# A change to a kernel

A Trainium2 kernel in raw Bass. Each change is traced through the code before it is run; then its result is given, and at the end why.

## The inputs

From the reference program:

~~~python
D_MODEL = 1024
BATCH = 1
SEQ = 512
DEPTH = 2
D_MIX = D_MODEL
N_DIRS = 2
DN_HEADS = 4
DN_DK = 128
DN_DV = 128
DN_KEY = DN_HEADS * DN_DK
DN_VAL = DN_HEADS * DN_DV
DN_CONV = 5
DN_CHUNK = 64
HY_WIDTH = D_MIX - DN_VAL
HY_ORDER = 2
HY_SHORT = 3
HY_EMB = 33
HY_FILTER_HIDDEN = 64
HY_DIRS = 2
HY_FAST_DECAY_PCT = 0.3
HY_SLOW_DECAY_PCT = 1.5
HY_DECAY_TARGET = 1e-2
D_FF = 2816
RMS_EPS = 1e-6
_O_Q = DN_KEY
_O_K = 2 * DN_KEY
_O_V = _O_K + DN_VAL
_O_Z = _O_V + DN_VAL
_O_B = _O_Z + N_DIRS * DN_HEADS
_O_A = _O_B + N_DIRS * DN_HEADS
D_IN = _O_A + 3 * HY_WIDTH
IN_SPLITS = (_O_Q, _O_K, _O_V, _O_Z, _O_B, _O_A)
N_MIXERS = 2
N_ATTN_LAYERS = (DEPTH + 1) // 2
N_POOL_LAYERS = DEPTH // 2
GRID_W = 64
EPS = 1e-6
HEAD_DIM = 64
N_HEADS = D_MODEL // HEAD_DIM
N_KV_HEADS = 4
GQA_GROUP = N_HEADS // N_KV_HEADS
Q_BLOCK = 128
ROPE_THETA = 10000.0
ROPE_PAIRS = HEAD_DIM // 4
QKV_DIM = (N_HEADS + 2 * N_KV_HEADS) * HEAD_DIM
POOL_WINDOWS = (2, 4, 8, 16)
MEM_LEN = 256
def setup_inputs(seed=0):
    out = dict(first_inputs(seed))
    for name, value in second_inputs(seed + 1).items():
        if name != "x":
            out[name + "_2"] = value
    return out
def setup_inputs(seed=0):
    import zlib
    import numpy as np
    out = dict(_drawn_inputs(seed))
    spreads = {}
    factors = {'ffn1_norm': 2.858,
     'dn_norm': 4.247,
     'hy_f_freq': 7.313,
     'hy_norm': 2.939,
     'ffn2_norm': 4.752,
     'attn_norm_2': 5.619,
     'attn_q_gain_2': 8.0,
     'attn_k_gain_2': 8.0,
     'xattn_norm_2': 7.494,
     'mem_norm_2': 5.213,
     'ffn_conv_b_2': 8.218,
     'pool_norm_2': 2.741,
     'pool_scale_2': 2.694,
     'ffn_norm_2': 3.156}
    for name, (base, spread) in spreads.items():
        noise = np.random.default_rng([zlib.crc32(name.encode()), seed]).standard_normal(out[name].shape)
        drawn = base * np.exp(spread * noise) if base else spread * noise
        out[name] = __import__('jax').numpy.asarray(drawn.astype(out[name].dtype))
    for name, factor in factors.items():
        out[name] = (out[name] * factor).astype(out[name].dtype)
    return out
~~~

## The kernel

This version passes the check below. Parts that the changes do not touch are left out, as marked.

~~~python
import math
from contextlib import ExitStack, contextmanager
import numpy as np
import concourse.bass as bass
from concourse import mybir
F32 = mybir.dt.float32
F32R = mybir.dt.float32r
ACT = mybir.ActivationFunctionType
ALU = mybir.AluOpType
AXIS = mybir.AxisListType
P = 128
T = 512
# ... lines 13 to 15 left out
TT = T // P
D_FF = 2816
NF = D_FF // P
HEADS = 4
DIRS = 2
DN_CONV = 5
# ... lines 22 to 24 left out
HY_CONV = 3
EMB = 33
HID = 64
EPS = 1e-6
A_HEADS, A_KV, A_DIM = 16, 4, 64
MEM = 256
MT = MEM // P
X_HEADS, X_DIM = 4, 256
POOL_WINDOWS = (2, 4, 8, 16)
C_FFN1, C_MIX, C_FFN2 = 0, 8, 16
C_DNCONV = 24
C_HYCONV = C_DNCONV + 12 * DN_CONV
C_HYBIAS = C_HYCONV + 12 * HY_CONV
# ... lines 38 to 45 left out
class Group:
    pass
# ... lines 48 to 51 left out
        self.steps = {}
# ... lines 53 to 58 left out
    def sem(self, what):
        if what not in self.made:
            self.made[what] = self.ctx.enter_context(self.nc.semaphore(f"{self.name}_{what}"))
        return self.made[what]
    def sb(self, name, shape, dtype=F32):
        return self.ctx.enter_context(self.nc.sbuf_tensor(f"{self.name}_{name}", shape, dtype))
# ... lines 65 to 78 left out
    def sem(self, what):
        return self.stage.sem(self.prefix + what)
class Steps:
    def __init__(self, eng, sem):
        self.eng, self.sem, self.count, self.base = eng, sem, 0, 0
    def then_wait(self, ins):
        ins.then_inc(self.sem, 1)
        self.count += 1
        self.eng.wait_ge(self.sem, self.base + self.count)
    @contextmanager
    def loop(self, i, turns, per_turn):
        before, self.base, self.count = self.base + self.count, self.base + self.count + i * per_turn, 0
        yield
        assert self.count == per_turn, self.count
        self.base, self.count = before + turns * per_turn, 0
def over_heads(ap, n):
    return ap.unsqueeze(2).broadcast_to([P, ap.shape[1], n])
def for_heads(ap, heads=HEADS):
    return ap.unsqueeze(1).broadcast_to([P, heads, ap.shape[1]])
# ... lines 98 to 107 left out
    def load(self, sp, S, turns=None):
# ... lines 109 to 119 left out
    def loads(self, sp, S, src, first, turns, base, width=UNIT):
# ... lines 121 to 125 left out
    def split_act(self, act, nc, S, slot, turn, width=UNIT):
# ... lines 127 to 132 left out
    def split_dve(self, dve, nc, S, slot, turn, width=UNIT):
# ... lines 134 to 139 left out
def norm_pe(pe, nc, m, S, ready=None, ssq=None):
# ... lines 141 to 144 left out
        last = nc.tensor.matmul(m.bank[7][:, t:t + 1], ssq[:, t * P:(t + 1) * P], m.inv_d[:, 0:1],
                                start=True, stop=True)
    last.then_inc(S.sem("mean_square"), 1)
    pe.wait_ge(S.sem("rinv_diag"), 1)
    last = nc.tensor.matmul(m.bank[6][:, :], m.ones[:, :], m.diag[:, :, :], start=True, stop=True)
    last.then_inc(S.sem("rinv_spread"), 1)
def norm_act(act, nc, m, S, dst=None, ring=None):
# ... lines 152 to 155 left out
    nc.scalar.activation(m.rms[:, 0:TT], m.bank[7][:, 0:TT], ACT.Sqrt, bias=m.eps[:, 0:1]).then_inc(S.sem("rms"), 1)
# ... lines 157 to 161 left out
def refine_rsqrt(nc, steps, y, root, square, tmp, eps=EPS):
    steps.then_wait(nc.vector.reciprocal(y, root))
    steps.then_wait(nc.vector.tensor_tensor(tmp, y, y, ALU.mult))
    steps.then_wait(nc.vector.scalar_tensor_tensor(tmp, square, eps, tmp, op0=ALU.add, op1=ALU.mult))
    steps.then_wait(nc.vector.tensor_scalar(tmp, tmp, -0.5, 1.5, ALU.mult, ALU.add))
    steps.then_wait(nc.vector.tensor_tensor(y, y, tmp, ALU.mult))
def norm_dve(dve, nc, m, S, steps, column, src=None, dst=None, ssq=True, ring=None):
# ... lines 169 to 195 left out
def square_dve(nc, m, steps, d):
    steps.then_wait(nc.vector.tensor_tensor(m.sq[:, :], m.x[:, d, :], m.x[:, d, :], ALU.mult))
    steps.then_wait(nc.vector.tensor_tensor(m.ssq[:, :], m.ssq[:, :], m.sq[:, :], ALU.add))
def pair_pe(pe, nc, m, S, ring, i, base, x_tiles, waits=None, free="pair_free"):
# ... lines 200 to 212 left out
def free_banks(dve, S, free="pair_free"):
    for slot in range(2):
        dve.sem_inc(S.sem(f"{free}{slot}"), 1)
def residual_dve(dve, nc, m, S, steps, d, psum, scale, free=None, column=None):
    xd = m.x[:, d, :]
    last = nc.vector.scalar_tensor_tensor(xd, psum, scale if column is None else column(d), xd,
                                          op0=ALU.mult, op1=ALU.add)
# ... lines 220 to 225 left out
def project(nc, m, S, ring, w, first, x_tiles, scale, then):
# ... lines 227 to 233 left out
    def act(eng):
        for slot in range(2):
            ring.split_act(eng, nc, S, slot, FIRST)
        for i in range(turns - 1):
            for slot in range(2):
                eng.wait_ge(S.sem(f"w_used{slot}"), i + 1)
                ring.split_act(eng, nc, S, slot, i + 1)
# ... lines 241 to 244 left out
    def dve(eng, steps):
        for i in range(turns):
            for slot in range(2):
                for j in range(2):
                    eng.wait_ge(S.sem(f"w_used{slot}" if j else f"tile_done{slot}"), i + 1)
                    residual_dve(eng, nc, m, S, steps, 4 * i + 2 * slot + j, m.bank[2 * slot + j][:, :], scale,
                                 (S.sem(f"pair_free{slot}"), i + 2) if j else None)
                if i + 1 < turns:
                    ring.split_dve(eng, nc, S, slot, i + 1)
# ... lines 254 to 256 left out
def ffn(nc, m, early, name, w_pair, pair_first, w_down, down_first, norm_column, scale, conv_column=None,
# ... lines 258 to 261 left out
    with Stage(nc, name) as S:
# ... lines 263 to 295 left out
        def _(act):
            norm_act(act, nc, m, S, ring=ring)
            def turn(i, next_width):
                for slot in range(2):
                    act.wait_ge(S.sem(f"tile_done{slot}"), i + 1)
                    if conv_column is None:
                        nc.scalar.activation(gate_s[:, slot, :], m.bank[2 * slot][:, :], ACT.Silu)\
                            .then_inc(S.sem(f"gate_silu{slot}"), 1)
                    else:
                        for j in range(2):
                            if j == 1:
                                act.wait_ge(S.sem(f"w_used{slot}"), i + 1)
                            c = conv_column(2 * i + slot, j)
                            nc.scalar.activation(conv_s[:, j, :], m.bank[2 * slot + j][:, :], ACT.Identity,
                                                 scale=c(1), bias=c(3)).then_inc(S.sem(f"mid_tap{slot}{j}"), 1)
                        act.wait_ge(S.sem(f"gate_conv{slot}"), i + 1)
                        nc.scalar.activation(conv_s[:, 0, :], conv_s[:, 0, :], ACT.Silu)\
                            .then_inc(S.sem(f"gate_silu{slot}"), 1)
                    act.wait_ge(S.sem(f"act_made{slot}"), i + 1)
                    nc.scalar.activation(a_hi[:, 2 * i + slot, :], gate_s[:, slot, :], ACT.Copy)\
                        .then_inc(S.sem(f"act_hi{slot}"), 1)
                    act.wait_ge(S.sem(f"w_used{slot}"), i + 1)
                    ring.split_act(act, nc, S, slot, i + 1, next_width)
# ... lines 319 to 332 left out
            def turn(i, next_width):
                for slot in range(2):
                    if conv_column is None:
                        dve.wait_ge(S.sem(f"gate_silu{slot}"), i + 1)
                        dve.wait_ge(S.sem(f"w_used{slot}"), i + 1)
                        made = nc.vector.tensor_tensor(gate_s[:, slot, :], gate_s[:, slot, :],
                                                       m.bank[2 * slot + 1][:, :], ALU.mult)
                    else:
                        for j in range(2):
                            dve.wait_ge(S.sem(f"mid_tap{slot}{j}"), i + 1)
                            c, o, b = conv_column(2 * i + slot, j), conv_s[:, j, :], m.bank[2 * slot + j]
                            steps.then_wait(nc.vector.scalar_tensor_tensor(
                                o[:, 1:T], b[:, 0:T - 1], c(0), o[:, 1:T], op0=ALU.mult, op1=ALU.add))
                            last = nc.vector.scalar_tensor_tensor(
                                o[:, 0:T - 1], b[:, 1:T], c(2), o[:, 0:T - 1], op0=ALU.mult, op1=ALU.add)
                            if j == 0:
                                last.then_inc(S.sem(f"gate_conv{slot}"), 1)
                            else:
                                steps.then_wait(last)
                        dve.wait_ge(S.sem(f"gate_silu{slot}"), i + 1)
                        made = nc.vector.tensor_tensor(gate_s[:, slot, :], conv_s[:, 0, :], conv_s[:, 1, :], ALU.mult)
                    made.then_inc(S.sem(f"act_made{slot}"), 1)
                    dve.wait_ge(S.sem(f"act_hi{slot}"), i + 1)
                    nc.vector.tensor_tensor(a_lo[:, 2 * i + slot, :], gate_s[:, slot, :],
                                            a_hi[:, 2 * i + slot, :].bitcast(F32), ALU.subtract)\
                        .then_inc(S.sem(f"act_ready{slot}"), 1)
                    ring.split_dve(dve, nc, S, slot, i + 1, next_width)
# ... lines 360 to 377 left out
def rows_pe(pe, nc, S, ring, turn, banks, x_tile, tiles, waits=None):
# ... lines 379 to 393 left out
def attention(nc, m, io, early, then):
    scale = float(A_DIM) ** -0.5
    with ExitStack() as ctx:
        def sb(name, shape, dtype=F32):
            return ctx.enter_context(nc.sbuf_tensor("a_" + name, shape, dtype))
        rot = sb("rot", [P, TT, 24, A_DIM])
        v_tok = sb("v_tok", [P, TT, A_KV, 2, A_DIM])
        q_t = sb("q_t", [P, 8, T])
        k_t = sb("k_t", [P, A_KV, T])
        with Stage(nc, "qkv") as S:
# ... lines 404 to 411 left out
            stat = S.sb("stat", [P, 5, 8])
# ... lines 413 to 418 left out
            def _(pe):
# ... lines 420 to 429 left out
                for n in range(12):
                    t, part = n // 3, n % 3
                    pe.wait_ge(S.sem("row_out"), 9 + t)
                    if n >= 4:
                        pe.wait_ge(S.sem("moved"), n - 3)
# ... lines 435 to 441 left out
            def _(act):
                norm_act(act, nc, m, S, ring=ring)
                for c in range(3):
# ... lines 445 to 448 left out
                    for t in range(TT):
                        n = 4 * c + t
                        act.wait_ge(S.sem("rows1"), n + 1)
                        heads = 8 if c < 2 else 4
                        bank = m.bank[4 * (c % 2) + t]
                        if n >= 2:
                            act.wait_ge(S.sem("summed"), n - 1)
                        nc.scalar.activation(sqs[:, n % 2, 0:heads * A_DIM], bank[:, 0:heads * A_DIM], ACT.Square)\
                            .then_inc(S.sem("squared"), 1)
# ... lines 458 to 462 left out
                        act.wait_ge(S.sem("summed"), n + 1)
                        nc.scalar.activation(stat[:, 1, 0:heads], stat[:, 0, 0:heads], ACT.Sqrt, scale=1.0 / A_DIM,
                                             bias=m.eps[:, 0:1]).then_inc(S.sem("rooted"), 1)
                for n in range(12):
# ... lines 467 to 470 left out
                    nc.scalar.activation(dst, m.bank[n % 4][:, :].rearrange("p (j n) -> p j n", j=4), ACT.Copy)\
                        .then_inc(S.sem("moved"), 1)
            @S.block.vector
            def _(dve):
# ... lines 475 to 481 left out
                for c in range(3):
# ... lines 483 to 485 left out
                    for t in range(TT):
                        n = 4 * c + t
                        heads, qk = (8, 0) if c < 2 else (4, 1)
                        w = heads * A_DIM
                        bank = m.bank[4 * (c % 2) + t]
                        dve.wait_ge(S.sem("squared"), n + 1)
                        nc.vector.tensor_reduce(stat[:, 0, 0:heads],
                                                sqs[:, n % 2, 0:w].rearrange("p (h d) -> p h d", d=A_DIM),
                                                AXIS.X, ALU.add).then_inc(S.sem("summed"), 1)
                        dve.wait_ge(S.sem("rooted"), n + 1)
                        ms = stat[:, 3, 0:heads]
                        steps.then_wait(nc.vector.tensor_scalar(ms, stat[:, 0, 0:heads], 1.0 / A_DIM, None, ALU.mult))
# ... lines 498 to 525 left out
        with Stage(nc, "attn") as S:
# ... lines 527 to 529 left out
            N = A_HEADS * TT
# ... lines 531 to 579 left out
            def _(act):
                for n in range(N + 9):
                    if n < N:
# ... lines 583 to 585 left out
                        nc.scalar.activation(prob[:, n % 4, :], m.bank[n % 4][:, :], ACT.Exp,
                                             bias=ntop[:, n % 4:n % 4 + 1], scale=scale,
# ... lines 588 to 639 left out
def cross_attention(nc, m, io, i, early, then):
    scale = float(X_DIM) ** -0.5
    H_T = lambda k: (m.h_hi[:, k, :], m.h_lo[:, k, :])
    with ExitStack() as ctx:
        def sb(name, shape, dtype=F32):
            return ctx.enter_context(nc.sbuf_tensor(f"x{i}_{name}", shape, dtype))
        q_t = sb("q_t", [P, KD, T])
        k_t = sb("k_t", [P, KD, MEM])
        v_mem = sb("v_mem", [P, MT, D])
        with Stage(nc, f"xproj{i}") as S:
# ... lines 650 to 662 left out
            def _(pe):
# ... lines 664 to 669 left out
                for turn in range(2, 6):
                    keys = turn < 4
                    n = MEM if keys else T
                    for slot in range(2):
                        pe.wait_ge(S.sem(f"w_split{slot}"), turn + 1)
                        if turn > 2:
                            pe.wait_ge(S.sem(f"moved{slot}"), 2 * (turn - 2))
# ... lines 677 to 688 left out
            def _(act):
# ... lines 690 to 698 left out
                for turn in range(2, 6):
                    for slot in range(2):
                        for j in range(2):
# ... lines 702 to 704 left out
                            nc.scalar.activation(dst, m.bank[2 * slot + j][:, 0:n], ACT.Copy)\
                                .then_inc(S.sem(f"moved{slot}"), 1)
# ... lines 707 to 729 left out
        with Stage(nc, f"xattn{i}") as S:
# ... lines 731 to 771 left out
            def _(act):
                for h in range(X_HEADS):
                    for t in range(TT):
# ... lines 775 to 777 left out
                        nc.scalar.activation(prob[:, t, :], m.bank[t][:, 0:MEM], ACT.Exp, bias=ntop[:, t:t + 1],
                                             scale=scale, accum_out=total[:, t:t + 1])\
# ... lines 780 to 791 left out
            def _(dve):
                steps = Steps(dve, S.sem("dve_steps"))
                for h in range(X_HEADS):
                    for t in range(TT):
                        dve.wait_ge(S.sem("scores_done"), 4 * h + t + 1)
                        steps.then_wait(nc.vector.tensor_reduce(top[:, t:t + 1], m.bank[t][:, 0:MEM], AXIS.X, ALU.max))
# ... lines 798 to 893 left out
def mixer_in(nc, m, early, io, L, qkv_t, z_t, hy_t, gates):
    with Stage(nc, "mixin") as S:
# ... lines 896 to 927 left out
        def _(act):
# ... lines 929 to 937 left out
            with act.Fori(0, 3) as i:
                for slot in range(2):
                    for j in range(2):
                        tile = 4 * i + 2 * slot + j
                        wait_tile(slot, j, i)
                        nc.scalar.activation(mid[:, 2 * slot + j, :], m.bank[2 * slot + j][:, :], ACT.Copy,
                                             scale=m.cols[:, bass.ds(C_DNCONV + DN_CONV * tile + 2, 1)])\
# ... lines 945 to 958 left out
            def hyena_turn(i, more):
                for slot in range(2):
                    for j in range(2):
                        tile = 4 * i + 2 * slot + j
                        wait_tile(slot, j, i + 4)
                        nc.scalar.activation(hy_t[:, tile, :], m.bank[2 * slot + j][:, :], ACT.Identity,
                                             scale=m.cols[:, bass.ds(C_HYCONV + HY_CONV * tile + 1, 1)],
                                             bias=m.cols[:, bass.ds(C_HYBIAS + tile, 1)])\
# ... lines 967 to 1024 left out
def filters(nc, m, io, L, dft, spec):
    with Stage(nc, "filter") as S:
# ... lines 1027 to 1097 left out
        def _(dve):
            steps = Steps(dve, S.sem("dve_steps"))
            dve.wait_ge(S.sem("net_loaded"), 96)
            for n in range(3):
# ... lines 1102 to 1108 left out
                steps.then_wait(nc.vector.tensor_scalar(turns_, turns_, -MAGIC, None, ALU.add))
# ... lines 1110 to 1143 left out
def hyena(nc, m, hy_t, dft, spec):
    with Stage(nc, "hyena") as S:
        half = T // 2
        fold = S.sb("fold", [P, 2, 2, HY])
        gates = S.sb("gates", [P, ORDERS, TT, HY])
# ... lines 1149 to 1156 left out
        stat = S.sb("stat", [P, 4, TT])
# ... lines 1158 to 1213 left out
        def _(act):
# ... lines 1215 to 1225 left out
            for n, t in enumerate((0, 2, 1, 3)):
                act.wait_ge(S.sem("gated"), TT + n + 1)
                nc.scalar.activation(tmp[:, 2, :], z[:, t, :], ACT.Square, accum_out=stat[:, 0, t:t + 1])\
                    .then_inc(S.sem("summed"), 1)
                act.wait_ge(S.sem("summed"), n + 1)
            nc.scalar.activation(stat[:, 1, :], stat[:, 0, :], ACT.Sqrt, scale=1.0 / HY, bias=m.eps[:, 0:1])\
                .then_inc(S.sem("rooted"), 1)
# ... lines 1233 to 1236 left out
        def _(dve):
# ... lines 1238 to 1241 left out
            for o in range(ORDERS):
                for f in range(TT):
# ... lines 1244 to 1252 left out
                    nc.vector.tensor_tensor(prod[:, 0, f, :], tmp[:, 0, :], tmp[:, 1, :], ALU.add)
# ... lines 1254 to 1258 left out
                for t in range(2):
# ... lines 1260 to 1262 left out
                    for i, op in enumerate((ALU.add, ALU.subtract)):
# ... lines 1264 to 1271 left out
                    if o == 0:
                        for i, op in enumerate((ALU.add, ALU.subtract)):
# ... lines 1274 to 1276 left out
            dve.wait_ge(S.sem("rooted"), 1)
            steps.then_wait(nc.vector.tensor_scalar(stat[:, 3, :], stat[:, 0, :], 1.0 / HY, None, ALU.mult))
            refine_rsqrt(nc, steps, stat[:, 2, :], stat[:, 1, :], stat[:, 3, :], m.rtmp[:, 0:TT])
            for t in range(TT):
                nc.vector.tensor_scalar(z[:, t, :], z[:, t, :], stat[:, 2, t:t + 1], None, ALU.mult)\
                    .then_inc(S.sem("scaled"), 1)
            for c in range(HYT):
                dve.wait_ge(S.sem("turned"), c + 1)
                weight = m.cols[:, C_HYNORM + c:C_HYNORM + c + 1]
                nc.vector.tensor_scalar(tmp[:, c, 0:half], m.bank[c][:, 0:half], weight, None, ALU.mult)
                nc.vector.tensor_scalar(tmp[:, c, half:T], m.bank[c][:, half:T][:, ::-1], weight, None, ALU.mult)\
                    .then_inc(S.sem("weighted"), 1)
# ... lines 1289 to 1295 stand in the diff
        a, neg = gates.tmp[:, 0], gates.tmp[:, 1]
        dtb = m.cols[:, C_DTB:C_DTB + 8].unsqueeze(1).broadcast_to([P, TT, 8])
        steps.then_wait(nc.vector.tensor_tensor(a, gates.raw[:, :, 8:16], dtb, ALU.add))
        steps.then_wait(nc.vector.tensor_scalar(neg, a, -1.0, None, ALU.mult))
        nc.vector.tensor_tensor(gates.tmp[:, 2], a, neg, ALU.min).then_inc(S.sem("minus_abs"), 1)
        steps.then_wait(nc.vector.tensor_scalar(a, a, 0.0, None, ALU.max))
        dve.wait_ge(S.sem("log_part"), 1)
        steps.then_wait(nc.vector.tensor_tensor(a, a, gates.tmp[:, 3], ALU.add))
# ... lines 1304 to 1309 stand in the diff
        dve.wait_ge(S.sem("exp_sum"), 1)
        nc.vector.tensor_tensor(gates.beta_exp[:, :, :], gates.beta[:, :, :], gates.exp_sum[:, :, :], ALU.mult)
    @S.block.scalar
    def _(act):
        nc.scalar.activation(gates.beta[:, :, :], gates.raw[:, :, 0:8], ACT.Sigmoid).then_inc(S.sem("beta"), 1)
        act.wait_ge(S.sem("minus_abs"), 1)
        nc.scalar.activation(gates.tmp[:, 3], gates.tmp[:, 2], ACT.Exp).then_inc(S.sem("exp_part"), 1)
        nc.scalar.activation(gates.ea[:, :], m.cols[:, C_ALOG:C_ALOG + 8], ACT.Exp)
# ... lines 1318 to 1323 stand in the diff
            last = nc.scalar.activation(gates.sum[:, :, 4 * l:4 * l + 4],
                                        m.bank[0][:, 16 * l:16 * l + 16].rearrange("p (t n) -> p t n", t=TT), ACT.Copy)
# ... lines 1326 to 1328 left out
        nc.scalar.activation(gates.exp_last[:, :, :], gates.last[:, :, :], ACT.Exp)
        act.wait_ge(S.sem("to_end"), 1)
# ... lines 1331 to 1345 stand in the diff
        def lane_buffers(l):
            b = Group()
# ... lines 1348 to 1358 stand in the diff
            b.grow = b.x8_t = sb("grow_x8_t")
            b.near, b.far = sb("near"), sb("far")
            b.attn, b.q_decayed = sb("attn"), sb("q_decayed")
# ... lines 1362 to 1368 stand in the diff
        def heads(bank):
            return bank[:, :].rearrange("p (h n) -> p h n", h=HEADS)
        def chunk(l, n):
            return n if l == 0 else 3 - n
        def sem(what, l):
            return S.sem(f"{what}{l}")
        @S.block.gpsimd
        def _(pool):
            with pool.Fori(0, TT) as n:
                for l, b in enumerate(lanes):
                    nc.gpsimd.tensor_copy(b.into[:, :, :], qkv_t[:, :, bass.ds(chunk(l, n) * P, P)])\
                        .then_inc(sem("chunk_in", l), 1)
                for l, b in enumerate(lanes):
                    pool.wait_ge(sem("attn_raw", l), n + 1)
                    nc.gpsimd.tensor_tensor(b.attn[:, :, :], b.attn[:, :, :], for_heads(m.masks[:, l, 0, :]), ALU.mult)\
                        .then_inc(sem("attn", l), 1)
                    pool.wait_ge(sem("exponentials", l), n + 1)
# ... lines 1386 to 1392 stand in the diff
                for h in range(HEADS):
                    last = nc.tensor.matmul(bank[:, h * P:(h + 1) * P], lhs_t[:, h, :], rhs[:, h, :],
                                            start=True, stop=True)
                if stop_sem is not None:
                    last.then_inc(stop_sem, 1)
            def turn(bank, src, stop_sem=None, at=0):
                for h in range(HEADS):
                    last = nc.tensor.transpose(bank[:, h * P:(h + 1) * P], src[:, at + h, :], m.ident[:, :])
                if stop_sem is not None:
                    last.then_inc(stop_sem, 1)
            with pe.Fori(0, TT) as n:
                def wait(what, l):
# ... lines 1405 to 1424 stand in the diff
                    turn(b.bank[1], b.far, sem("xy", l))
                for l, b in enumerate(lanes):
                    wait("xy_moved", l)
                    wait("p1", l)
                    product(b.bank[0], b.near, b.x)
                    product(b.bank[1], b.x, b.near, sem("x2_done", l))
                for l, b in enumerate(lanes):
                    wait("x2_moved", l)
                    product(b.bank[0], b.x2_t, b.x2)
                    product(b.bank[1], b.x2, b.x2_t, sem("x4_done", l))
                    product(b.bank[2], b.x2_t, b.p[0], sem("p2_done", l))
                for l, b in enumerate(lanes):
                    wait("x4_moved", l)
                    product(b.bank[0], b.x4, b.x4_t, sem("x8_done", l))
                    wait("p2", l)
                    product(b.bank[2], b.x4_t, b.p[1], sem("p3_done", l))
                for l, b in enumerate(lanes):
                    wait("x8_moved", l)
                    wait("p3", l)
                    product(b.bank[2], b.x8_t, b.p[0], sem("p4_done", l))
                for l, b in enumerate(lanes):
                    wait("p4", l)
                    turn(b.bank[0], b.p[1], sem("p4_turned", l))
                for l, b in enumerate(lanes):
                    wait("p4_moved", l)
                    product(b.bank[0], b.x8_t, b.y)
                    product(b.bank[1], b.y, b.x8_t, sem("z_done", l))
                for l, b in enumerate(lanes):
                    wait("z_moved", l)
                    product(b.bank[0], b.x4_t, b.x4)
                    product(b.bank[1], b.x4, b.x4_t, sem("z2_done", l))
                    product(b.bank[2], b.x4_t, b.p[1], sem("r1_done", l))
                for l, b in enumerate(lanes):
                    wait("z2_moved", l)
                    product(b.bank[0], b.x2, b.x2_t, sem("z4_done", l))
                    wait("r1", l)
                    product(b.bank[2], b.x2_t, b.p[0], sem("r2_done", l))
                for l, b in enumerate(lanes):
                    wait("z4_moved", l)
                    wait("r2", l)
                    product(b.bank[2], b.x4_t, b.p[1], sem("r3_done", l))
                for l, b in enumerate(lanes):
                    wait("r3", l)
                    product(b.bank[0], b.p[0], b.v)
                    product(b.bank[1], b.k_beta, b.p[0], sem("uw_done", l))
                for l, b in enumerate(lanes):
                    wait("uw_moved", l)
                    product(b.bank[0], b.w_t, b.state, sem("ws_done", l))
                for l, b in enumerate(lanes):
                    wait("v_new", l)
                    wait("attn", l)
                    wait("q_decayed", l)
                    for h in range(HEADS):
                        o = b.bank[3][:, h * P:(h + 1) * P]
# ... lines 1479 to 1487 stand in the diff
                def wait(what, l):
# ... lines 1489 to 1506 stand in the diff
                    nc.scalar.activation(b.across[:, :, :], b.across[:, :, :], ACT.Exp)
                    nc.scalar.activation(b.grow[:, :, :], heads(b.bank[3]), ACT.Exp).then_inc(sem("exponentials", l), 1)
                for moved, done, moves in (
                        ("xy_moved", "xy", lambda b: ((b.x, 0), (b.y, 1))),
                        ("x2_moved", "x2_done", lambda b: ((b.x2, 0), (b.x2_t, 1))),
                        ("x4_moved", "x4_done", lambda b: ((b.x4, 0), (b.x4_t, 1))),
                        ("x8_moved", "x8_done", lambda b: ((b.x8_t, 0),)),
                        ("p4_moved", "p4_turned", lambda b: ((b.x8_t, 0),)),
                        ("z_moved", "z_done", lambda b: ((b.x4, 0), (b.x4_t, 1))),
                        ("z2_moved", "z2_done", lambda b: ((b.x2, 0), (b.x2_t, 1))),
                        ("z4_moved", "z4_done", lambda b: ((b.x4_t, 0),)),
                        ("uw_moved", "uw_done", lambda b: ((b.u, 0), (b.w_t, 1)))):
                    for l, b in enumerate(lanes):
# ... lines 1520 to 1526 stand in the diff
                        last.then_inc(sem(moved, l), 1)
        @S.block.vector
        def _(dve):
            steps = Steps(dve, S.sem("dve_steps"))
            for l, b in enumerate(lanes):
                steps.then_wait(nc.vector.memset(b.state[:, :, :], 0.0))
            with dve.Fori(0, TT) as n:
                def wait(what, l):
# ... lines 1535 to 1561 stand in the diff
                                                                over_heads(columns(gates.sum, l), P), ALU.subtract))
# ... lines 1563 to 1572 stand in the diff
                                                                over_heads(columns(gates.beta, l), P), ALU.mult))
                        wait("exponentials", l)
                        nc.vector.tensor_tensor(b.attn[:, :, :], heads(b.bank[1]), b.across[:, :, :], ALU.mult)\
                            .then_inc(sem("attn_raw", l), 1)
                        steps.then_wait(nc.vector.tensor_tensor(b.a[:, :, :], b.a[:, :, :], b.down[:, :, :], ALU.mult))
# ... lines 1578 to 1583 stand in the diff
                                                ALU.subtract).then_inc(sem("p1", l), 1)
                    for level, (what, sign) in enumerate((("p2", ALU.add), ("p3", ALU.add), ("p4", ALU.add),
                                                          ("r1", ALU.subtract), ("r2", ALU.add), ("r3", ALU.add))):
                        for l, b in enumerate(lanes):
                            wait(what + "_done", l)
                            nc.vector.tensor_tensor(b.p[(level + 1) % 2][:, :, :], b.p[level % 2][:, :, :],
                                                    heads(b.bank[2]), sign).then_inc(sem(what, l), 1)
                    for l, b in enumerate(lanes):
                        wait("ws_done", l)
                        nc.vector.tensor_tensor(b.v_new[:, :, :], b.u[:, :, :], heads(b.bank[0]), ALU.subtract)\
                            .then_inc(sem("v_new", l), 1)
                    for l, b in enumerate(lanes):
                        wait("o_done", l)
                        for h in range(HEADS):
                            last = nc.vector.scalar_tensor_tensor(
                                b.state[:, h, :], b.state[:, h, :], gates.exp_last[:, chunk(l, n), 4 * l + h:4 * l + h + 1],
                                b.bank[2][:, h * P:(h + 1) * P], op0=ALU.mult, op1=ALU.add)
                        last.then_inc(sem("state", l), 1)
                        nc.vector.tensor_copy(out[l][:, :, bass.ds(chunk(l, n) * P, P)], heads(b.bank[3]))\
                            .then_inc(sem("o_out", l), 1)
    with Stage(nc, "delta_out") as S:
        both = S.sb("both", [P, HEADS, T])
        sqs = S.sb("sqs", [P, HEADS, T])
# ... lines 1607 to 1610 left out
        def _(pe):
            for h in range(HEADS):
                pe.wait_ge(S.sem("squared"), h + 1)
                for t in range(TT):
                    c = h * TT + t
                    last = nc.tensor.matmul(m.bank[7][:, c:c + 1], sqs[:, h, t * P:(t + 1) * P], m.inv_d[:, 1:2],
                                            start=True, stop=True)
            last.then_inc(S.sem("mean_square"), 1)
            for h in range(HEADS):
                pe.wait_ge(S.sem("diag"), h + 1)
                nc.tensor.matmul(m.bank[h][:, :], m.ones[:, :], m.diag[:, :, :], start=True, stop=True)\
                    .then_inc(S.sem("spread"), 1)
        @S.block.scalar
        def _(act):
            for h in range(HEADS):
                act.wait_ge(S.sem("added"), h + 1)
                nc.scalar.activation(sqs[:, h, :], both[:, h, :], ACT.Square).then_inc(S.sem("squared"), 1)
            act.wait_ge(S.sem("mean_square"), 1)
            nc.scalar.activation(m.rms[:, :], m.bank[7][:, 0:16], ACT.Sqrt, bias=m.eps[:, 0:1])\
# ... lines 1630 to 1634 left out
        def _(dve):
# ... lines 1636 to 1641 left out
            for h in range(HEADS):
                if h:
                    dve.wait_ge(S.sem("spread"), h)
                nc.vector.tensor_tensor(m.diag[:, :, :], for_heads(m.ident[:, :], TT),
                                        over_heads(m.rinv[:, h * TT:(h + 1) * TT], P), ALU.mult)\
                    .then_inc(S.sem("diag"), 1)
# ... lines 1648 to 1658 left out
    def sb(name, shape, dtype=F32):
        return ctx.enter_context(nc.sbuf_tensor(name, shape, dtype))
# ... lines 1661 to 1666 left out
    m.sq = sb("sq", [P, T])
    m.diag = sb("diag", [P, TT, P])
    m.ident = sb("ident", [P, P])
    m.ones = sb("ones", [P, P])
    m.inv_d = sb("inv_d", [P, 4])
    m.masks = sb("masks", [P, DIRS, 3, P])
    m.eps = sb("eps", [P, 1])
# ... lines 1674 to 1679 left out
    m.bank = [ctx.enter_context(nc.psum_tensor(f"bank{b}", [P, T], F32)) for b in range(8)]
    return m
def begin(nc, m, io):
    with Stage(nc, "begin") as S:
        @S.block.sync
        def _(sp):
            sp.dma_start(m.x[:, :, :], io["x_t"]).then_inc(S.sem("x_loaded"), 16)
            sp.dma_start(m.ident[:, :], io["c_ident"]).then_inc(S.sem("consts"), 16)
# ... lines 1688 to 1713 left out
def final_norm(nc, m, name, which, out=None, then=None):
# ... lines 1715 to 1751 left out
def mixer(nc, m, io, L, early, out_early, then):
    with ExitStack() as ctx:
        def sb(name, shape):
            return ctx.enter_context(nc.sbuf_tensor("mix_" + name, shape, F32))
        gates = Group()
        gates.raw, gates.tmp, gates.ea = sb("raw", [P, TT, 16]), sb("tmp", [P, 4, TT, 8]), sb("ea", [P, 8])
        gates.g, gates.beta = sb("g", [P, TT, 8]), sb("beta", [P, TT, 8])
        gates.sum, gates.last, gates.to_end = sb("sum", [P, TT, 8]), sb("last", [P, TT, 8]), sb("to_end", [P, TT, 8])
        gates.exp_sum, gates.exp_last = sb("exp_sum", [P, TT, 8]), sb("exp_last", [P, TT, 8])
        gates.beta_exp = sb("beta_exp", [P, TT, 8])
        qkv_t = sb("qkv_t", [P, 12, T])
# ... lines 1763 to 1926 left out
~~~

## The check

Each version is built for the chip and then run in the instruction-level simulator with its race detector on. The run must end, and the outputs must be finite and agree with the reference within bounds. A version can fail by a data race, a semaphore race, a deadlock, NaN or inf, wrong values, a read of memory that it has not written, or a refusal by the build. The simulator fills memory that was never written with NaN and refuses most reads of bytes that still belong to an earlier tile. The race detector takes semaphore waits and drains, with what follows from them, as order. Queue order serves between TensorE's matmuls and transposes, except in the row-tile case below; on another engine it does not order a compute instruction's write after an earlier compute instruction's read, whatever the distance. It also counts as data races, when nothing orders them, two engines on one PSUM bank and 32-partition quadrant, reads included; two matmuls from different row tiles of one tiling mode into one bank and quadrant; and two Pool instructions in which different Q7 cores both read or both write the same 16 partitions, the cores being counted from each operand's start partition. A wait on an engine's compute instruction covers its earlier compute instructions. Most reads of SBUF or PSUM bytes last written under another tensor's name are refused, padding included.

## Change 1, to the kernel above

~~~diff
--- before.py
+++ after.py
@@ -1289,7 +1289,52 @@
                 dve.wait_ge(S.sem("o_hi"), c + 1)
                 nc.vector.tensor_tensor(m.h_lo[:, HYT + c, :], tmp[:, c, :], m.h_hi[:, HYT + c, :].bitcast(F32),
                                         ALU.subtract)
-def gate_values(nc, m, S, gates):
+def unit_length(nc, m, S, qkv_t):
+    N = 2 * HEADS
+    sq = S.sb("squares", [P, N, T])
+    stat = S.sb("stat", [P, 4, N * TT])
+    diag = S.sb("diag", [P, 2, TT, P])
+    def act(eng):
+        for j in range(N):
+            nc.scalar.activation(sq[:, j, :], qkv_t[:, j, :], ACT.Square).then_inc(S.sem("squared"), 1)
+        eng.wait_ge(S.sem("squares_summed"), 1)
+        nc.scalar.activation(stat[:, 1, :], m.bank[7][:, 0:N * TT], ACT.Sqrt, bias=m.eps[:, 0:1])\
+            .then_inc(S.sem("rooted"), 1)
+    def pe_sums(eng):
+        for j in range(N):
+            eng.wait_ge(S.sem("squared"), j + 1)
+            for t in range(TT):
+                last = nc.tensor.matmul(m.bank[7][:, j * TT + t:j * TT + t + 1], sq[:, j, t * P:(t + 1) * P],
+                                        m.inv_d[:, 2:3], start=True, stop=True)
+        last.then_inc(S.sem("squares_summed"), 1)
+    def pe_spread(eng):
+        for j in range(N):
+            eng.wait_ge(S.sem("inverse_diag"), j + 1)
+            if j >= 4:
+                eng.wait_ge(S.sem("unit"), j - 3)
+            nc.tensor.matmul(m.bank[2 + j % 4][:, :], m.ones[:, :], diag[:, j % 2, :, :], start=True, stop=True)\
+                .then_inc(S.sem("inverse_spread"), 1)
+    def dve(eng, steps):
+        eng.wait_ge(S.sem("rooted"), 1)
+        refine_rsqrt(nc, steps, stat[:, 2, :], stat[:, 1, :], m.bank[7][:, 0:N * TT], stat[:, 3, :])
+        q = stat[:, 2, 0:HEADS * TT]
+        steps.then_wait(nc.vector.tensor_scalar(q, q, float(P) ** -0.5, None, ALU.mult))
+        def scale(j):
+            eng.wait_ge(S.sem("inverse_spread"), j + 1)
+            nc.vector.tensor_tensor(qkv_t[:, j, :], qkv_t[:, j, :], m.bank[2 + j % 4][:, :], ALU.mult)\
+                .then_inc(S.sem("unit"), 1)
+        for j in range(N):
+            if j >= 2:
+                scale(j - 2)
+            nc.vector.tensor_tensor(diag[:, j % 2, :, :], for_heads(m.ident[:, :], TT),
+                                    over_heads(stat[:, 2, j * TT:(j + 1) * TT], P), ALU.mult)\
+                .then_inc(S.sem("inverse_diag"), 1)
+        scale(N - 2)
+        scale(N - 1)
+    u = Group()
+    u.act, u.pe_sums, u.pe_spread, u.dve = act, pe_sums, pe_spread, dve
+    return u
+def gate_values(nc, m, S, gates, unit):
     @S.block.vector
     def _(dve):
         steps = Steps(dve, S.sem("dve_steps"))
@@ -1304,6 +1349,7 @@
         ea = gates.ea[:, :].unsqueeze(1).broadcast_to([P, TT, 8])
         steps.then_wait(nc.vector.tensor_tensor(a, a, ea, ALU.mult))
         nc.vector.tensor_scalar(gates.g[:, :, :], a, -1.0, None, ALU.mult).then_inc(S.sem("g_ready"), 1)
+        unit.dve(dve, steps)
         dve.wait_ge(S.sem("sums_out"), 1)
         nc.vector.tensor_tensor(gates.to_end[:, :, :], gates.last[:, :, :], gates.sum[:, :, :], ALU.subtract)\
             .then_inc(S.sem("to_end"), 1)
@@ -1318,6 +1364,7 @@
         act.wait_ge(S.sem("exp_part"), 1)
         nc.scalar.activation(gates.tmp[:, 3], gates.tmp[:, 3], ACT.Ln, bias=m.inv_d[:, 2:3])\
             .then_inc(S.sem("log_part"), 1)
+        unit.act(act)
         act.wait_ge(S.sem("sums"), 1)
         nc.scalar.activation(gates.last[:, :, :], m.bank[1][:, 0:32].rearrange("p (t n) -> p t n", t=TT), ACT.Copy)
         for l in range(DIRS):
@@ -1331,15 +1378,17 @@
         nc.scalar.activation(gates.to_end[:, :, :], gates.to_end[:, :, :], ACT.Exp)
     @S.block.tensor
     def _(pe):
+        unit.pe_sums(pe)
         pe.wait_ge(S.sem("g_ready"), 1)
         for l in range(DIRS):
             nc.tensor.matmul(m.bank[0][:, 16 * l:16 * l + 16], m.masks[:, l, 0, :], gates.g[:, :, 4 * l:4 * l + 4],
                              start=True, stop=True)
         nc.tensor.matmul(m.bank[1][:, 0:32], m.ones[:, :], gates.g[:, :, :], start=True, stop=True)\
             .then_inc(S.sem("sums"), 1)
+        unit.pe_spread(pe)
 def delta_rule(nc, m, z_t, qkv_t, gates, then):
     with Stage(nc, "gates") as S:
-        gate_values(nc, m, S, gates)
+        gate_values(nc, m, S, gates, unit_length(nc, m, S, qkv_t))
     out = [nc.alloc_sbuf_tensor_at(f"delta_out{l}", [P, HEADS, T], F32, offset=m.h_at + l * KD * T * 4)
            for l in range(DIRS)]
     with Stage(nc, "delta") as S:
@@ -1348,11 +1397,10 @@
             def sb(name):
                 return S.sb(f"{name}{l}", [P, HEADS, P])
             b.into = S.sb(f"into{l}", [P, 3 * HEADS, P])
-            b.q = b.a = sb("q_a")
-            b.k = b.u = sb("k_u")
+            b.q_t, b.k_t = b.into[:, 0:HEADS, :], b.into[:, HEADS:2 * HEADS, :]
+            b.a, b.u = sb("a"), sb("u")
             b.k_beta, b.k_end, b.v = sb("k_beta"), sb("k_end"), sb("v")
-            b.q_t = b.x2 = sb("q_t_x2")
-            b.k_t = b.x2_t = sb("k_t_x2_t")
+            b.x2, b.x2_t = sb("x2"), sb("x2_t")
             b.gaps = b.w_t = sb("gaps_w_t")
             b.down = b.x4 = sb("down_x4")
             b.across = b.x4_t = sb("across_x4_t")
@@ -1362,7 +1410,6 @@
             b.x, b.y = sb("x"), sb("y")
             b.p = [sb("p_even"), sb("p_odd")]
             b.v_new, b.state = sb("v_new"), sb("state")
-            b.stat = S.sb(f"stat{l}", [P, 4, 8])
             b.bank = [m.bank[3 * l + i] for i in range(3)] + [m.bank[6 + l]]
             return b
         lanes = [lane_buffers(l) for l in range(DIRS)]
@@ -1386,7 +1433,9 @@
                     nc.gpsimd.tensor_tensor(b.q_decayed[:, :, :], b.q_t[:, :, :], b.grow[:, :, :], ALU.mult)\
                         .then_inc(sem("q_decayed", l), 1)
                 for l, b in enumerate(lanes):
-                    pool.wait_ge(sem("chunk_rows", l), n + 1)
+                    pool.wait_ge(sem("kk_qk", l), n + 1)
+                    pool.wait_ge(sem("v_rows", l), n + 1)
+                    pool.wait_ge(sem("q_decayed", l), n + 1)
         @S.block.tensor
         def _(pe):
             def product(bank, lhs_t, rhs, stop_sem=None):
@@ -1405,20 +1454,19 @@
                     pe.wait_ge(sem(what, l), n + 1)
                 for l, b in enumerate(lanes):
                     wait("chunk_in", l)
-                    for i in range(3):
-                        turn(b.bank[i], b.into, sem("chunk_rows", l) if i == 2 else None, at=HEADS * i)
+                    product(b.bank[0], b.k_t, b.k_t)
+                    product(b.bank[1], b.k_t, b.q_t, sem("kk_qk", l))
+                for l, b in enumerate(lanes):
+                    pe.wait_ge(sem("state", l), n)
+                    turn(b.bank[2], b.into, sem("k_rows", l), at=HEADS)
                 for l, b in enumerate(lanes):
                     wait("mask_g", l)
+                    pe.wait_ge(sem("o_out", l), n)
                     nc.tensor.matmul(b.bank[3][:, :], m.ones[:, :], b.gaps[:, :, :], start=True, stop=True)\
                         .then_inc(sem("sum_spread", l), 1)
                 for l, b in enumerate(lanes):
-                    wait("qk_normed", l)
-                    turn(b.bank[0], b.q)
-                    turn(b.bank[1], b.k, sem("qk_turned", l))
-                for l, b in enumerate(lanes):
-                    wait("qk_moved", l)
-                    product(b.bank[0], b.k_t, b.k_t)
-                    product(b.bank[1], b.k_t, b.q_t, sem("kk_qk", l))
+                    wait("k_scaled", l)
+                    turn(b.bank[2], b.into, sem("v_rows", l), at=2 * HEADS)
                 for l, b in enumerate(lanes):
                     wait("near_far", l)
                     turn(b.bank[0], b.near)
@@ -1479,9 +1527,6 @@
                         nc.tensor.matmul(o, b.state[:, h, :], b.q_decayed[:, h, :], start=True, stop=False)
                         nc.tensor.matmul(o, b.v_new[:, h, :], b.attn[:, h, :], start=False, stop=True)
                     product(b.bank[2], b.k_end, b.v_new, sem("o_done", l))
-                for l, b in enumerate(lanes):
-                    wait("state", l)
-                    wait("o_out", l)
         @S.block.scalar
         def _(act):
             with act.Fori(0, TT) as n:
@@ -1489,18 +1534,6 @@
                     act.wait_ge(sem(what, l), n + 1)
                 def move(dst, bank):
                     return nc.scalar.activation(dst[:, :, :], heads(bank), ACT.Copy)
-                for l, b in enumerate(lanes):
-                    wait("chunk_rows", l)
-                    nc.scalar.activation(b.q_t[:, :, :], heads(b.bank[0]), ACT.Square)
-                    nc.scalar.activation(b.k_t[:, :, :], heads(b.bank[1]), ACT.Square).then_inc(sem("squared", l), 1)
-                for l, b in enumerate(lanes):
-                    wait("summed", l)
-                    nc.scalar.activation(b.stat[:, 1, :], b.stat[:, 0, :], ACT.Sqrt, bias=m.eps[:, 0:1])\
-                        .then_inc(sem("rooted", l), 1)
-                for l, b in enumerate(lanes):
-                    wait("qk_turned", l)
-                    move(b.q_t, b.bank[0])
-                    move(b.k_t, b.bank[1]).then_inc(sem("qk_moved", l), 1)
                 for l, b in enumerate(lanes):
                     wait("gap_signs", l)
                     nc.scalar.activation(b.down[:, :, :], b.down[:, :, :], ACT.Exp, scale=-1.0)
@@ -1520,7 +1553,7 @@
                         wait(done, l)
                         if moved == "z4_moved":
                             wait("r1_done", l)
-                        if moved == "x2_moved":
+                        if moved == "x8_moved":
                             wait("q_decayed", l)
                         for dst, i in moves(b):
                             last = move(dst, b.bank[i])
@@ -1535,27 +1568,18 @@
                     dve.wait_ge(sem(what, l), n + 1)
                 def columns(values, l):
                     return values[:, chunk(l, n), 4 * l:4 * l + 4]
-                with steps.loop(n, TT, DIRS * 11):
+                with steps.loop(n, TT, DIRS * 3):
                     for l, b in enumerate(lanes):
                         nc.vector.tensor_tensor(b.gaps[:, :, :], for_heads(m.masks[:, l, 0, :]),
                                                 over_heads(columns(gates.g, l), P), ALU.mult)\
                             .then_inc(sem("mask_g", l), 1)
                     for l, b in enumerate(lanes):
-                        wait("squared", l)
-                        nc.vector.tensor_reduce(b.stat[:, 0, 0:4], b.q_t[:, :, :], AXIS.X, ALU.add)
-                        nc.vector.tensor_reduce(b.stat[:, 0, 4:8], b.k_t[:, :, :], AXIS.X, ALU.add)\
-                            .then_inc(sem("summed", l), 1)
-                    for l, b in enumerate(lanes):
-                        wait("rooted", l)
-                        refine_rsqrt(nc, steps, b.stat[:, 2, :], b.stat[:, 1, :], b.stat[:, 0, :], b.stat[:, 3, :])
-                        steps.then_wait(nc.vector.tensor_scalar(b.stat[:, 2, 0:4], b.stat[:, 2, 0:4],
-                                                                float(P) ** -0.5, None, ALU.mult))
-                        nc.vector.tensor_tensor(b.q[:, :, :], heads(b.bank[0]), over_heads(b.stat[:, 2, 0:4], P),
-                                                ALU.mult)
-                        steps.then_wait(nc.vector.tensor_tensor(b.k[:, :, :], heads(b.bank[1]),
-                                                                over_heads(b.stat[:, 2, 4:8], P), ALU.mult))
-                        nc.vector.tensor_tensor(b.v[:, :, :], heads(b.bank[2]), over_heads(columns(gates.beta, l), P),
-                                                ALU.mult).then_inc(sem("qk_normed", l), 1)
+                        wait("k_rows", l)
+                        nc.vector.tensor_tensor(b.k_beta[:, :, :], heads(b.bank[2]),
+                                                over_heads(columns(gates.beta_exp, l), P), ALU.mult)
+                        nc.vector.tensor_tensor(b.k_end[:, :, :], heads(b.bank[2]),
+                                                over_heads(columns(gates.to_end, l), P), ALU.mult)\
+                            .then_inc(sem("k_scaled", l), 1)
                     for l, b in enumerate(lanes):
                         wait("sum_spread", l)
                         steps.then_wait(nc.vector.tensor_tensor(b.gaps[:, :, :], heads(b.bank[3]),
@@ -1563,10 +1587,6 @@
                         nc.vector.tensor_scalar(b.down[:, :, :], b.gaps[:, :, :], 0.0, None, ALU.max)
                         nc.vector.tensor_scalar(b.across[:, :, :], b.gaps[:, :, :], 0.0, None, ALU.min)\
                             .then_inc(sem("gap_signs", l), 1)
-                        nc.vector.tensor_tensor(b.k_beta[:, :, :], b.k[:, :, :],
-                                                over_heads(columns(gates.beta_exp, l), P), ALU.mult)
-                        steps.then_wait(nc.vector.tensor_tensor(b.k_end[:, :, :], b.k[:, :, :],
-                                                                over_heads(columns(gates.to_end, l), P), ALU.mult))
                     for l, b in enumerate(lanes):
                         wait("kk_qk", l)
                         steps.then_wait(nc.vector.tensor_tensor(b.a[:, :, :], heads(b.bank[0]),
@@ -1578,6 +1598,10 @@
                         nc.vector.tensor_tensor(b.near[:, :, :], b.a[:, :, :], for_heads(m.masks[:, l, 1, :]), ALU.mult)
                         nc.vector.tensor_tensor(b.far[:, :, :], b.a[:, :, :], for_heads(m.masks[:, l, 2, :]),
                                                 ALU.mult).then_inc(sem("near_far", l), 1)
+                    for l, b in enumerate(lanes):
+                        wait("v_rows", l)
+                        nc.vector.tensor_tensor(b.v[:, :, :], heads(b.bank[2]), over_heads(columns(gates.beta, l), P),
+                                                ALU.mult)
                     for l, b in enumerate(lanes):
                         wait("xy_moved", l)
                         nc.vector.tensor_tensor(b.p[0][:, :, :], for_heads(m.ident[:, :]), b.x[:, :, :],
~~~

### Trace

1. Hunks in order.
- New `unit_length`: SBUF `squares` [P,8,512], `stat` [P,4,32], `diag` [P,2,4,128]; bank 7 columns 0..31, banks 2..5; semaphores `squared`, `squares_summed`, `rooted`, `inverse_diag`, `inverse_spread`, `unit`; rewrites `qkv_t` tiles 0..7 in place.
- `gate_values`: `unit.dve` after `g_ready`, `unit.act` after `log_part`, `unit.pe_sums` first and `unit.pe_spread` last on TensorE.
- Lane buffers: `q_t`, `k_t` become views of `into`; `a`, `u`, `x2`, `x2_t` stand alone; the lane `stat` goes.
- Pool: the `chunk_rows` wait becomes `kk_qk`, `v_rows`, `q_decayed`.
- TensorE: kk/qk products come first; bank 2 carries k rows, then v rows; waits `state` >= n and `o_out` >= n move from the loop end to the next trip.
- ScalarE: squares, roots and q/k moves go; the `q_decayed` wait moves from `x2_moved` to `x8_moved`.
- VectorE: normalisation goes; `k_beta`, `k_end` read bank 2; `v` moves after `near_far`; 11 steps become 3.

2. Sums in the gates stage. For j=0, t=0 the stationary operand is `sq[:, 0, 0:128]` and the moving one `m.inv_d[:, 2:3]`, giving one column per token group. Is that constant 1? The passing code uses the same column as the bias of `ACT.Ln` for log(1+exp), so it must be 1. Columns run 0..31, and each matmul starts and stops, so clearing written-bits loses no open sum. `squared` >= j+1 orders each read of `sq`. The final matmul raises `squares_summed`, and ScalarE waits for it before `Sqrt` on bank 7. Correct operands, correct order.

3. VectorE reads bank 7 in `scalar_tensor_tensor(tmp, square, eps, tmp...)`. One tensor input is in PSUM and one in SBUF, which the Trainium skill's PSUM page permits (two PSUM inputs would not be). Does it meet ScalarE on the same bank? `eng.wait_ge(S.sem("rooted"), 1)` follows ScalarE's read. TensorE meanwhile writes banks 0 and 1, then 2..5. `stat` row 1 is written by `Sqrt`, row 3 and row 2 by the refine before their reads, each through `then_wait`; row 0 is never read. The q scaling also waits. Closed.

4. The spread by hand. j=0: VectorE writes `diag` slot 0, `inverse_diag`=1; TensorE writes bank 2, `inverse_spread`=1. j=1: slot 1, bank 3. j=2: `scale(0)` waits 1, multiplies tile 0, `unit`=1, and slot 0 is then rewritten after matmul 0 has finished reading it. j=4: `scale(2)` waits 3; TensorE needs `inverse_diag` 5 and `unit` 1 before reusing bank 2. j=7: TensorE needs `unit` 4, raised by `scale(3)`, issued at j=5. Tail: `scale(6)` and `scale(7)` wait 7 and 8. Output column t*128+n is the inverse norm of token n in group t, on every partition, matching `qkv_t[:, j, :]`. No cycle and no overwrite.

5. Can VectorE rewrite `qkv_t` while ScalarE still squares it? `rooted` is raised by ScalarE's later `Sqrt`, and that wait covers the eight Squares before it. It precedes every `scale`. Closed.

6. Deadlock across the gates stage. ScalarE reaches `unit.act` after `exp_part`, and raises `log_part` before it, so VectorE can reach `g_ready`. ScalarE's Squares feed `pe_sums`; TensorE then takes `g_ready`, raises `sums`, and goes on to the spread. ScalarE, past `rooted`, meets `sums` and copies banks 0 and 1 while VectorE works on banks 2..5. VectorE's wait for `sums_out` comes after the spread, which ScalarE does not wait for before it raises `sums_out`. The order is acyclic.

7. Space. Gates grows by about 20.5 KiB; the whole total cannot be formed. The delta stage trades four aliased 2 KiB buffers for four separate ones that replace the same four allocations, minus `stat`, so it does not grow. Its two lanes already hold far more than the new gates buffers.

8. `into` as a live operand. Readers in trip n: kk/qk products, k turn, v turn, and Pool's `q_decayed`. Pool refills for n+1 only after `kk_qk`, `v_rows` and its own `q_decayed` reach n+1, for both lanes. The k turn precedes the v turn on TensorE, so `v_rows` covers it. First trip: `chunk_in` >= 1 precedes the first product. Pool's copy and multiply use the same partitions per core. Closed.

9. Banks 0 and 1 at the start of trip n+1, with the end-of-loop waits gone. Bank 0 last held `w_t` times state, read into `v_new`; TensorE waits `v_new` n+1 before the output products. Bank 1 last held the uw product, read by ScalarE; TensorE waits `uw_moved`. So the early products at n=1 find both banks released.

10. Bank 2. At n=0 `state` >= 0 passes at once; at n=1 and n=3 the waits are 1 and 3, each raised after VectorE has read the previous `k_end` product. k rows: `k_rows`, two VectorE reads, `k_scaled` on the second, then the v turn. Could the p2 product overwrite v rows before VectorE reads them? VectorE reads bank 2 for `b.v` before the `p1` instruction, and TensorE has `wait("p1", l)` before x2 and hence before p2. Covered, as is the uw read of `b.v`.

11. Bank 3 and state. `o_out` >= n follows VectorE's copy of the previous output, before the ones-by-gaps matmul. The `state` wait at n also precedes every read of the state in trip n. For n=0 the memsets precede `mask_g` on VectorE, and TensorE waits for that.

12. `k_beta`, `k_end` and `b.v` are rewritten early. VectorE passed `o_done` of trip n-1, whose product follows TensorE's uw product and reads `k_end`, so the old readers are finished. New consumers sit behind `k_scaled` and `p1`. `gaps` shares with `w_t`; `ws_done` n-1 was passed by VectorE.

13. `grow` shares with `x8_t`. Does delaying the `q_decayed` wait let ScalarE overwrite it? The first write to `x8_t` is in `x8_moved`, exactly where the new wait stands. `x2`, `x2_t` no longer alias `q_t`, `k_t`, so `x2_moved` needs none. Pool's `q_decayed` depends only on `attn_raw` and `exponentials`, both earlier than x8, so no cycle.

14. Steps per lane: gaps subtraction, beta multiply of `a`, and `a` by `down`: 3, times 2 lanes is 6, matching `DIRS * 3`. The rewrite of `a` in the next trip follows `near_far`, TensorE and the next `kk_qk`, so the read of `near` and `far` is ordered. `attn` and `q_decayed` are rewritten after VectorE's `o_done`, Pool's by way of `attn_raw`.

15. Values. Old code normalised rows, scaled q by P^-0.5 and turned them back; new code scales the same channels per token before any product, and turns k for `k_beta` and `k_end`. The algebra agrees in fp32.

16. Weighing: no fault was met. The riskiest new access is bank 2 used three times per trip; `pe.wait_ge(sem("state", l), n)`, `k_scaled` and `p1` order it. The forecast is a pass, with some remaining risk in unprinted lines of the stage class.

Verdict before the run: it passes the check (chance of passing: 87 in 100).

### Result

The version passed the check.

## Why change 1 passed

A near version failed with a data race:

~~~text
RaceCondition: Single-core race (core 0)
WRITE(delta_into0) without proper synchronization with prior op READ(delta_into0) which is Pool instruction #16, but this WRITE is only synchronized with Pool instructions through #13.
Prior Instruction I-3044 :  PL TensorTensor wait:S[delta_exponentials0]>=R[Pool_tmp_3039] out=[dt.float32@delta_q_decayed0_set:[[512, 128], [1, 512]]] in=[dt.float32@delta_into0_set:[[1536, 128], [1, 512]], dt.float32@delta_grow_x8_t0_set:[[512, 128], [1, 512]]] op=AluOpType.mult  update:S[delta_q_decayed0]++1
[cut]
~~~

From that version to this one:

~~~diff
--- before.py
+++ after.py
@@ -1436,4 +1436,5 @@
                     pool.wait_ge(sem("kk_qk", l), n + 1)
                     pool.wait_ge(sem("v_rows", l), n + 1)
+                    pool.wait_ge(sem("q_decayed", l), n + 1)
         @S.block.tensor
         def _(pe):
@@ -1553,4 +1554,6 @@
                         if moved == "z4_moved":
                             wait("r1_done", l)
+                        if moved == "x8_moved":
+                            wait("q_decayed", l)
                         for dst, i in moves(b):
                             last = move(dst, b.bank[i])
~~~

The easiest place to break was the Pool loop. `b.q_t` and `b.k_t` are now views of `b.into`, so `b.into` has a late reader: Pool's own `q_decayed` multiply reads `b.q_t`, after `attn_raw` and `exponentials`. The next trip's `nc.gpsimd.tensor_copy(b.into[:, :, :], ...)` rewrites those bytes. `kk_qk` and `v_rows` cover only TensorE's reads. The Pool read is covered by `pool.wait_ge(sem("q_decayed", l), n + 1)`, for both lanes, at the end of each trip.

The near version lacked that line and also ScalarE's `q_decayed` wait at `x8_moved`, which guards `grow` and not `into`. Its message names the reader of `into`: I-3044, a Pool TensorTensor with `delta_into0` as input and `update:S[delta_q_decayed0]++1`, counted as Pool instruction #16, while the write is "only synchronized with Pool instructions through #13". The writing instruction is cut; the only instruction of the printed delta stage that writes `into0` is lane 0's copy, so it is that copy in a later trip.

The rule that decides comes from the stated check: on an engine other than TensorE, queue order does not order a compute instruction's write after an earlier compute instruction's read. The message applies it. Before change 1, `q_t` was not a view of `into`, so only TensorE's turns read `into`, and the `chunk_rows` wait was enough. The remaining refill, bank and step-count orders follow from the printed waits.

On a chip. No chip run of this version is shown, and a pass in the simulator leaves that open.

The trace in hindsight. The forecast was right. Step 8 decided it: the refill waits for `kk_qk`, `v_rows` and "its own `q_decayed`", the wait the near version lacked. One count is false: step 16 has bank 2 "used three times per trip", but TensorE fills it nine times, by two turns and seven products. The waits that the step names still order the new uses, so the forecast does not rest on the count. Step 2 inferred the value 1 of `inv_d` column 2 from its use as the `Ln` bias, since the fill is left out; the correct outputs support that. Step 7 could not form the space total; the build accepted the kernel, which settles it.

To carry over. When a buffer that Pool refills gains a late Pool reader through a new view, check that Pool has a wait that covers that reader, or an explicit drain, before the next refill, not only waits on TensorE's reads.
